# A change to a kernel

A Trainium2 kernel in Tile for eight cores. Each change is traced through the code before it is run; then its result is given, and at the end why.

## The inputs

From the reference program:

~~~python
D_MODEL = 2048
BATCH = 1
SEQ = 256
DEPTH = 1
DEC_BATCH = 1
DEC_SEQ = 256
PAST_LEN = 128
GRID_W = 64
NA_HEADS = 8
NA_HEAD_DIM = 128
NA_WIN_H = 8
NA_WIN_W = 16
MLA_HEADS = 8
Q_LORA = 512
KV_LORA = 512
NOPE_DIM = 128
ROPE_DIM = 64
V_DIM = 128
ROPE_BASE = 10000.0
Q_BLOCK = 128
N_EXPERTS = 16
EC_CAPACITY = 2
EXPERT_FF = 1024
EPS = 1e-6
NA_WIDTH = NA_HEADS * NA_HEAD_DIM
MLA_WIDTH = MLA_HEADS * V_DIM
MIX_WIDTH = NA_WIDTH + MLA_WIDTH
QK_DIM = NOPE_DIM + ROPE_DIM
P_TOTAL = 3 * NA_WIDTH + Q_LORA + KV_LORA + ROPE_DIM
SPLITS = (NA_WIDTH, 2 * NA_WIDTH, 3 * NA_WIDTH, 3 * NA_WIDTH + Q_LORA, 3 * NA_WIDTH + Q_LORA + KV_LORA)
kernel_name = 'hymba_na_mla_expert_choice_encoder'
_drawn_inputs = setup_float32
def setup_float32(seed: int = 0) -> dict:
    key = jax.random.key(0)
    ks = jax.random.split(key, 24)
    f32 = jnp.float32
    L = DEPTH
    def nrm(k, shape, fan_in):
        return jax.random.normal(k, shape, f32) * (fan_in ** -0.5)
    def gain(k, shape):
        return 1.0 + 0.05 * jax.random.normal(k, shape, f32)
    return {
        'x_prompt': jax.random.normal(ks[0], (BATCH, SEQ, D_MODEL), f32),
        'x_sample': jax.random.normal(ks[1], (DEC_BATCH, DEC_SEQ, D_MODEL), f32),
        'norm1_g': gain(ks[2], (L, D_MODEL)),
        'w_in': nrm(ks[3], (L, D_MODEL, P_TOTAL), D_MODEL),
        'na_q_norm': gain(ks[4], (L, NA_HEAD_DIM)),
        'na_k_norm': gain(ks[5], (L, NA_HEAD_DIM)),
        'na_rpb': 0.02 * jax.random.normal(ks[6], (L, NA_HEADS, 2 * NA_WIN_H - 1, 2 * NA_WIN_W - 1), f32),
        'q_a_norm': gain(ks[7], (L, Q_LORA)),
        'w_q_up': nrm(ks[8], (L, Q_LORA, MLA_HEADS * QK_DIM), Q_LORA),
        'kv_a_norm': gain(ks[9], (L, KV_LORA)),
        'w_kv_up': nrm(ks[10], (L, KV_LORA, MLA_HEADS * (NOPE_DIM + V_DIM)), KV_LORA),
        'mla_qn_norm': gain(ks[11], (L, NOPE_DIM)),
        'mla_qr_norm': gain(ks[12], (L, ROPE_DIM)),
        'mla_kn_norm': gain(ks[13], (L, NOPE_DIM)),
        'mla_kr_norm': gain(ks[14], (L, ROPE_DIM)),
        'na_out_norm': gain(ks[15], (L, NA_WIDTH)),
        'mla_out_norm': gain(ks[16], (L, MLA_WIDTH)),
        'w_out': nrm(ks[17], (L, MIX_WIDTH, D_MODEL), MIX_WIDTH),
        'norm2_g': gain(ks[18], (L, D_MODEL)),
        'w_router': nrm(ks[19], (L, D_MODEL, N_EXPERTS), D_MODEL),
        'w_gate': nrm(ks[20], (L, N_EXPERTS, D_MODEL, EXPERT_FF), D_MODEL),
        'w_up': nrm(ks[21], (L, N_EXPERTS, D_MODEL, EXPERT_FF), D_MODEL),
        'w_down': nrm(ks[22], (L, N_EXPERTS, EXPERT_FF, D_MODEL), EXPERT_FF),
    }
def setup_float32(seed=0):
    import zlib
    import numpy as np
    out = dict(_drawn_inputs(seed))
    spreads = {}
    factors = {'na_rpb': 3.702,
     'mla_qr_norm': 3.684,
     'mla_kr_norm': 3.103,
     'mla_qn_norm': 4.958,
     'mla_kn_norm': 4.629,
     'norm2_g': 2.785}
    for name, (base, spread) in spreads.items():
        noise = np.random.default_rng([zlib.crc32(name.encode()), seed]).standard_normal(out[name].shape)
        drawn = base * np.exp(spread * noise) if base else spread * noise
        out[name] = __import__('jax').numpy.asarray(drawn.astype(out[name].dtype))
    for name, factor in factors.items():
        out[name] = (out[name] * factor).astype(out[name].dtype)
    return out
def setup_inputs():
    return {k: jnp.asarray(v).astype(jnp.bfloat16) for k, v in setup_float32(0).items()}
~~~

## The kernel

This version passes the check below.

~~~python
import numpy as np
from concourse import bass, mybir
CORES = ("core_a", "core_b", "hbm")
F32 = mybir.dt.float32
BF = mybir.dt.bfloat16
F16 = mybir.dt.float16
F32R = mybir.dt.float32r
ACT = mybir.ActivationFunctionType
ALU = mybir.AluOpType
AX = mybir.AxisListType
EPS = 1e-6
GROUPS = [list(range(8))]
KB = 1024
N_C = 15
CHUNK_AT = ([134 + 4 * i for i in range(N_C)] + [54 + 4 * i for i in range(7)] + [82 + 4 * i for i in range(9)]
            + [34, 38] + [42, 46, 50] + [0, 4, 8, 12])
def input_shard_spec():
    return {
        "na_rpb": (None, CORES, None, None),
        "q_a_norm": (None, ("core_b", "hbm")),
        "kv_a_norm": (None, ("core_b", "hbm")),
        "w_q_up": (None, None, CORES),
        "w_kv_up": (None, None, CORES),
        "na_out_norm": (None, CORES),
        "mla_out_norm": (None, CORES),
        "w_out": (None, None, CORES),
        "w_gate": (None, CORES, None, None),
        "w_up": (None, CORES, None, None),
        "w_down": (None, CORES, None, None),
    }
def _tables():
    i = np.arange(256)
    inv = (1.0 / (np.float32(10000.0) ** (np.arange(16, dtype=np.float32) / np.float32(16)))).astype(np.float32)
    ar = (i // 64).astype(np.float32)[:, None] * inv
    ac = (i % 64).astype(np.float32)[:, None] * inv
    tab = np.zeros((128, 256), np.float32)
    for d in range(64):
        a = ar if d < 32 else ac
        j = d % 16
        tab[d] = np.cos(a[:, j])
        tab[64 + d] = np.sin(a[:, j]) * (-1.0 if d % 32 < 16 else 1.0)
    eye = np.eye(128, dtype=np.float32)
    dup = (np.arange(128)[:, None] % 64 == np.arange(128)[None, :] % 64).astype(np.float32)
    rsum = (np.arange(128)[:, None] % 16 == np.arange(16)[None, :]).astype(np.float32)
    slot = (np.arange(128) % 32 + 1).astype(np.float32)[:, None]
    return tab, eye, dup, rsum, slot
def kernel(tc, ins, outs):
    nc = tc.nc
    pid = nc.partition_id()
    tab, eye, dup, rsum, slot = _tables()
    iota = np.tile(np.arange(1, 33, dtype=np.float32)[None], (128, 1))
    half8 = np.zeros((128, 2), np.float32)
    half8[:4, 0] = 1 / 512.0
    half8[4:8, 1] = 1 / 512.0
    d_eye = nc.inline_tensor(eye, name="c_eye")
    cst = np.concatenate([tab, dup, rsum, slot, iota, half8], axis=1)
    d_cst = nc.inline_tensor(np.ascontiguousarray(cst), name="c_cst")
    own = np.zeros((8, 128, 72), np.float32)
    for c in range(8):
        own[c, :, 0] = float(c >= 4)
        own[c, :, 1:65] = tab[:, (c % 4) * 64:(c % 4) * 64 + 64]
        for sx in range(2):
            for e in range(2):
                own[c, sx * 32 + 2 * c + e, 65 + sx * 2 + e] = 1.0
    d_own = nc.inline_tensor(own.reshape(8 * 128, 72), name="c_own")
    from contextlib import ExitStack
    with ExitStack() as ctx:
        sb = ctx.enter_context(tc.tile_pool(name="sb", bufs=1))
        ar = ctx.enter_context(tc.tile_pool(name="ar", bufs=1))
        wk = ctx.enter_context(tc.tile_pool(name="wk", bufs=3))
        def at(off, shape, dt, name, bufs=1):
            return ar.tile(shape, dt, name=name, tag=name, offset=int(off * KB), bufs=bufs)
        psp = ctx.enter_context(tc.tile_pool(name="ps", bufs=8, space=bass.MemoryType.PSUM))
        dr = ctx.enter_context(tc.tile_pool(name="dr", bufs=1, space=bass.MemoryType.DRAM))
        def ps(shape=(128, 512), dt=F32, name="ps"):
            return psp.tile(list(shape), dt, name=name, tag="ps")
        V, S, G, T = nc.vector, nc.scalar, nc.gpsimd, nc.tensor
        mm = T.matmul
        def rsq(out, in_, scale=1.0, bias=0.0):
            S.activation(out=out, in_=in_, func=ACT.Ln, scale=scale, bias=bias)
            S.activation(out=out, in_=out, func=ACT.Exp, scale=-0.5)
        S.preload_act_table_set("natural_log_exp_and_others")
        DEP = mybir.DependencyInfo(mybir.DependencyClass.Sync, mybir.DependencyReason.DATA)
        ORD = mybir.DependencyInfo(mybir.DependencyClass.NoSync, mybir.DependencyReason.DATA)
        pin = tc.keep_in_program_order
        win = ins["w_in"][0].rearrange("(k p) n -> p k n", p=128)
        wl = at(54, [128, 16, 128], BF, "wl")
        wpe = at(74, [128, 16, 64], BF, "wpe")
        wqkv = at(34, [128, 3, 16, 128], BF, "wqkv")
        x = at(178, [128, 4, 2048], BF, "x")
        eyef = sb.tile([128, 128], F32, name="eyef")
        gre = sb.tile([18, 128], BF, name="gre")
        grr = sb.tile([2, 128], BF, name="grr")
        grn = sb.tile([22, 128], BF, name="grn")
        S.dma_start(out=gre[0:16], in_=ins["norm1_g"][0].rearrange("(k p) -> k p", p=128))
        G.dma_start(out=eyef[:], in_=d_eye[:, :])
        nc.sync.dma_start(out=wl[:], in_=win[:, :, bass.ds(pid * 128 + 3072, 128)])
        S.dma_start(out=gre[16:17], in_=ins["q_a_norm"][0:1, :])
        S.dma_start(out=gre[17:18], in_=ins["kv_a_norm"][0:1, :])
        S.dma_start(out=grr[0:1, 0:64], in_=ins["mla_qr_norm"][0:1, :])
        S.dma_start(out=grr[1:2, 0:64], in_=ins["mla_kr_norm"][0:1, :])
        for s, k in enumerate(("x_prompt", "x_sample")):
            xv = ins[k][0].rearrange("(t p) d -> p t d", p=128)
            for t in range(2):
                nc.sync.dma_start(out=x[:, 2 * s + t], in_=xv[:, t])
        eyeb = sb.tile([128, 128], BF, name="eyeb")
        V.tensor_copy(out=eyeb[:], in_=eyef[:])
        eyeh = sb.tile([128, 128], F16, name="eyeh")
        V.tensor_copy(out=eyeh[:], in_=eyef[:])
        owt = sb.tile([128, 72], F32, name="owt")
        G.dma_start(out=owt[:], in_=d_own[bass.ds(pid * 128, 128), :])
        cstt = sb.tile([128, 435], F32, name="cstt")
        G.dma_start(out=cstt[:], in_=d_cst[:, :])
        rpbb = at(91.5, [64, 15, 31], BF, "rpbb")
        G.dma_start(out=rpbb[:], in_=ins["na_rpb"][0].rearrange("o a b -> o (a b)").to_broadcast([64, 465]).rearrange("o (a b) -> o a b", b=31))
        flg, tabo = owt[:, 0:1], owt[:, 1:65]
        esel = owt[0:48, 65:69].rearrange("p (s e) -> p s e", s=2)
        tabt, dupt, rsumt = cstt[:, 0:256], cstt[:, 256:384], cstt[:, 384:400]
        slott, iotat, half8t = cstt[:, 400:401], cstt[:, 401:433], cstt[0:8, 433:435]
        nc.sync.dma_start(out=wpe[:], in_=win[:, :, 4096:4160])
        for i in range(3):
            nc.sync.dma_start(out=wqkv[:, i], in_=win[:, :, bass.ds(pid * 128 + 1024 * i, 128)])
        for r, n in ((16, "na_q_norm"), (17, "na_k_norm"), (18, "mla_qn_norm"), (19, "mla_kn_norm"),
                     (20, "na_out_norm"), (21, "mla_out_norm")):
            G.dma_start(out=grn[r:r + 1], in_=ins[n][0:1, :])
        G.dma_start(out=grn[0:16], in_=ins["norm2_g"][0].rearrange("(k p) -> k p", p=128))
        rp = at(94.5, [64, 7, 128], BF, "rp")
        G.memset(rp[:], 0.0)
        G.tensor_copy(out=rp[:, :, 48:79], in_=rpbb[:, 4:11])
        dscr = dr.tile([64 * 896], BF, name="dscr")
        nc.sync.dma_start(out=dscr[:].rearrange("(a b) -> a b", a=64), in_=rp[:].rearrange("p a b -> p (a b)"))
        wq = at(82, [128, 4, 192], BF, "wq")
        nc.sync.dma_start(out=wq[:], in_=ins["w_q_up"][0].rearrange("(k p) n -> p k n", p=128))
        wkv = at(83.5, [128, 4, 256], BF, "wkv")
        nc.sync.dma_start(out=wkv[:], in_=ins["w_kv_up"][0].rearrange("(k p) n -> p k n", p=128))
        bias = at(90.5, [128, 2, 4, 64], BF, "bias")
        for rq in range(4):
            base = (3 - rq) * 128 + 63
            src = bass.AP(tensor=dscr[:].tensor, offset=dscr[:].offset + base, ap=[[895, 64], [128, 4], [1, 64]])
            nc.sync.dma_start(out=bias[(rq % 2) * 64:(rq % 2) * 64 + 64, rq // 2], in_=src)
        wo = at(46, [128, 16, 256], BF, "wo")
        wr = sb.tile([128, 2, 16], BF, name="wr")
        g2o = sb.tile([128, 2], BF, name="g2o")
        onesb = sb.tile([128, 128], BF, name="onesb")
        V.memset(onesb[:], 1.0)
        onesf = sb.tile([128, 128], F32, name="onesf")
        V.memset(onesf[:], 1.0)
        c8 = sb.tile([8, 128], F32, name="c8")
        V.memset(c8[:], 1.0 / 1024)
        wge = [ins["w_gate"][0, e].rearrange("(k p) f -> p k f", p=128) for e in range(2)]
        wue = [ins["w_up"][0, e].rearrange("(k p) f -> p k f", p=128) for e in range(2)]
        wde = [ins["w_down"][0, e].rearrange("(k p) f -> p k f", p=128) for e in range(2)]
        order = [(src[e][:, kq * 2:kq * 2 + 2]) for src in (wge, wue) for kq in range(8) for e in range(2)]
        order += [wde[e][:, kq:kq + 1] for kq in range(8) for e in range(2)]
        stream = []
        prev = []
        def push(count):
            for _ in range(count):
                n = len(stream)
                if n >= len(order):
                    return
                src = order[n]
                t = ar.tile([128, 2048], BF, name="wch", tag="wch%d" % n, offset=CHUNK_AT[n % len(CHUNK_AT)] * KB)
                i = nc.sync.dma_start(out=t[:].rearrange("p (k f) -> p k f", f=src.shape[2]), in_=src)
                if len(prev) >= 2:
                    tc.add_manual_dep(i.ins, prev[-2].ins.name, DEP, reason="pace")
                if prev:
                    tc.add_manual_dep(i.ins, prev[-1].ins.name, ORD, reason="order")
                prev.append(i)
                stream.append(t)
        gsw = grr[:, 64:128].rearrange("o (a b c) -> o a b c", a=2, b=2)
        gsr = grr[:, 0:64].rearrange("o (a b c) -> o a b c", a=2, b=2)
        g1c = sb.tile([128, 18], F32, name="g1c")
        g1b = g1c[:, 0:16].unsqueeze(2).to_broadcast([128, 16, 128])
        g1b6 = g1c[:, 0:16].unsqueeze(2).to_broadcast([128, 16, 64])
        lhi = wl
        llo = at(58, [128, 16, 128], BF, "llo")
        gl = sb.tile([128, 1], F32, name="gl")
        ssq = sb.tile([128, 4], F32, name="ssq")
        junk = at(70, [128, 2048], BF, "junk")
        xT = at(0, [128, 16, 512], BF, "xT")
        grc = sb.tile([128, 2], F32, name="grc")
        tk = sb.tile([128, 64], F32, name="tk")
        phi = at(62, [128, 16, 128], BF, "phi")
        plo = at(66, [128, 16, 128], BF, "plo")
        payf = at(78, [128, 512], F32, "payf")
        pay = payf[:].bitcast(BF)
        lfs = {}
        def lf_mul(i):
            lfs[i] = at(118, [128, 4, 128], F32, "f5", 2)
            V.tensor_tensor(out=lfs[i][:], in0=wl[:, 4 * i:4 * i + 4], in1=g1b[:, 4 * i:4 * i + 4], op=ALU.mult)
            S.copy(out=lhi[:, 4 * i:4 * i + 4], in_=lfs[i][:])
        def lf_lo(i):
            V.tensor_tensor(out=llo[:, 4 * i:4 * i + 4], in0=lfs[i][:], in1=lhi[:, 4 * i:4 * i + 4], op=ALU.subtract)
        xps = {}
        def x_tr(t):
            for h in range(2):
                p = ps((128, 8, 128), BF)
                for kk in range(8):
                    T.transpose(p[:, kk], x[:, t, (h * 8 + kk) * 128:(h * 8 + kk + 1) * 128], eyeb[:])
                xps[t, h] = p
        def x_ev(t):
            S.copy(out=xT[:, 0:8, t * 128:(t + 1) * 128], in_=xps[t, 0][:])
            V.tensor_copy(out=xT[:, 8:16, t * 128:(t + 1) * 128], in_=xps[t, 1][:])
        def pf_mul(i):
            lfs[i] = at(118, [128, 8, 64], F32, "f5", 2)
            ks = slice(8 * i, 8 * i + 8)
            V.tensor_tensor(out=lfs[i][:], in0=wpe[:, ks], in1=g1b6[:, ks], op=ALU.mult)
            S.copy(out=phi[:, ks, 0:64], in_=lfs[i][:])
        def pf_lo(i):
            ks = slice(8 * i, 8 * i + 8)
            V.tensor_tensor(out=plo[:, ks, 0:64], in0=lfs[i][:], in1=phi[:, ks, 0:64], op=ALU.subtract)
        lat_ps = [ps((128, 256)) for _ in range(2)]
        def lat(s, hl):
            w = (lhi, llo)[hl]
            for k in range(16):
                mm(lat_ps[s][:], lhsT=w[:, k], rhs=xT[:, k, s * 256:(s + 1) * 256],
                   start=hl == 0 and k == 0, stop=hl == 1 and k == 15)
        def payload(s):
            a = slice(s * 256, (s + 1) * 256)
            b = slice(512 + s * 256, 512 + (s + 1) * 256)
            V.tensor_scalar(out=pay[:, a], in0=lat_ps[s][:], scalar1=gl[:], scalar2=None, op0=ALU.mult)
            V.scalar_tensor_tensor(out=pay[:, b], in0=lat_ps[s][:], scalar=gl[:], in1=pay[:, a], op0=ALU.mult, op1=ALU.subtract)
        E3 = {mybir.EngineType.PE, mybir.EngineType.DVE, mybir.EngineType.Activation}
        with tc.manual_schedule(engines=E3):
            p = ps((128, 18), BF)
            T.transpose(p[:], gre[:], eyeb[:18, :18])
            V.tensor_copy(out=g1c[:], in_=p[:])
            lf_mul(0)
            lf_mul(1)
            lf_lo(0)
            x_tr(0)
            x_tr(1)
            x_tr(2)
            lf_mul(2)
            lf_lo(1)
            x_ev(0)
            lf_mul(3)
            x_ev(1)
            lf_lo(2)
            lf_lo(3)
            for t in range(2):
                S.activation(out=junk[:], in_=x[:, t], func=ACT.Square, accum_out=ssq[:, t:t + 1])
            lat(0, 0)
            x_tr(3)
            lat(0, 1)
            x_ev(2)
            x_ev(3)
            lat(1, 0)
            lat(1, 1)
            for b in range(2):
                V.tensor_copy(out=gsw[:, :, b], in_=gsr[:, :, 1 - b])
            pf_mul(0)
            pf_mul(1)
            pf_lo(0)
            pf_lo(1)
            V.tensor_tensor(out=gl[:], in0=g1c[:, 17:18], in1=g1c[:, 16:17], op=ALU.subtract)
            V.scalar_tensor_tensor(out=gl[:], in0=gl[:], scalar=flg, in1=g1c[:, 16:17], op0=ALU.mult, op1=ALU.add)
            payload(0)
            for i in range(2):
                for t in (phi, plo):
                    tv = t[:, 8 * i:8 * i + 8].rearrange("p k (h a b c) -> p k h a b c", h=2, a=2, b=2)
                    for b in range(2):
                        for a in range(2):
                            G.tensor_copy(out=tv[:, :, 1, a, b], in_=tv[:, :, 0, a, 1 - b])
            xTo = at(76, [128, 16, 64], BF, "xTo")
            V.tensor_copy(out=xTo[:], in_=xT[:, :, bass.ds(pid * 64, 64)])
            gw = wqkv[:].bitcast(F16)
            def gw_act(i, ks):
                for k in ks:
                    S.activation(out=gw[:, i, k], in_=wqkv[:, i, k], func=ACT.Copy, scale=g1c[:, k:k + 1])
            gw_act(0, range(16))
            payload(1)
            lsq = at(122, [128, 512], BF, "b5", 2)
            for s in range(2):
                S.activation(out=lsq[:, s * 256:(s + 1) * 256], in_=lat_ps[s][:], func=ACT.Square)
            p = ps((128, 2), BF)
            T.transpose(p[:], grr[:], eyeb[:2, :2])
            V.tensor_copy(out=grc[:], in_=p[:])
            V.tensor_scalar(out=tk[:], in0=tabo, scalar1=grc[:, 1:2], scalar2=None, op0=ALU.mult)
            kp = ps((128, 64))
            n = 0
            for w in (phi, plo):
                for k in range(16):
                    mm(kp[:], lhsT=w[:, k], rhs=xTo[:, k], start=n == 0, stop=n == 31)
                    n += 1
            p = ps((1, 512))
            mm(p[:], lhsT=onesb[:, 0:1], rhs=lsq[:], start=True, stop=True)
            pay2 = at(112.5, [1, 512], F32, "pay2")
            S.copy(out=pay2[:], in_=p[:])
            S.activation(out=junk[:], in_=x[:, 3], func=ACT.Square, accum_out=ssq[:, 3:4])
            kpt = sb.tile([128, 64], F32, name="kpt")
            V.tensor_tensor(out=kpt[:], in0=kp[:], in1=tk[:], op=ALU.mult)
            kps = sb.tile([64, 64], F32, name="kps")
            S.activation(out=kps[:], in_=kp[0:64], func=ACT.Square, scale=0.125)
            for t in range(2, 4):
                S.activation(out=junk[:], in_=x[:, t], func=ACT.Square, accum_out=ssq[:, t:t + 1])
            for i in (1, 2):
                V.tensor_tensor(out=gw[:, i], in0=wqkv[:, i], in1=g1b, op=ALU.mult)
            raws, qk, sqs = [], [], []
            def na_proj(i):
                raw = ps()
                for k in range(16):
                    mm(raw[:], lhsT=gw[:, i, k], rhs=xT[:, k], start=k == 0, stop=k == 15)
                raws.append(raw)
            na_proj(0)
            na_proj(1)
            ms1 = sb.tile([128, 4], F32, name="ms1")
            V.tensor_scalar(out=ms1[:], in0=ssq[:], scalar1=1.0 / 2048, scalar2=EPS, op0=ALU.mult, op1=ALU.add)
            p = ps((1, 512))
            for t in range(4):
                mm(p[:, t * 128:(t + 1) * 128], lhsT=ms1[:, t:t + 1], rhs=eyef[:], start=True, stop=True)
            eps1 = at(114.5, [1, 512], BF, "eps1")
            V.tensor_scalar(out=eps1[:], in0=p[:], scalar1=EPS, scalar2=None, op0=ALU.mult)
            eps1o = sb.tile([1, 64], BF, name="eps1o")
            V.tensor_copy(out=eps1o[:], in_=eps1[:, bass.ds(pid * 64, 64)])
            kd = ps((128, 64))
            mm(kd[:], lhsT=dupt, rhs=kpt[:], start=True, stop=True)
            pvT = ps()
            for k in range(16):
                mm(pvT[:], lhsT=gw[:, 2, k], rhs=xT[:, k], start=k == 0, stop=k == 15)
            km = ps((128, 64))
            mm(km[:], lhsT=onesf[0:64, :], rhs=kps[:], start=True, stop=False)
            mm(km[:], lhsT=onesb[0:1, :], rhs=eps1o[:], start=False, stop=True)
            kr = sb.tile([128, 64], F32, name="kr")
            rsq(kr[:], km[:])
            r1 = sb.tile([128, 4], F32, name="r1")
            rsq(r1[:], ms1[:])
            vT = at(118, [128, 512], F32, "f5", 2)
            V.tensor_copy(out=vT[:], in_=pvT[:])
            kpay = at(80, [128, 64], F32, "kpay")
            V.tensor_tensor(out=kpay[:], in0=kd[:], in1=kr[:], op=ALU.mult)
        lallf = at(16, [128, 8, 512], F32, "lall")
        lall = lallf[:].bitcast(BF)
        kall = at(32, [128, 8, 64], F32, "kall")
        lss = at(110.5, [8, 512], F32, "lss")
        with tc.collective(replica_groups=GROUPS, shared_outs=[lallf[:], lss[:], kall[:]], sems=3) as cc:
            i0 = cc.remote_dma_broadcast_einops(lallf[:], payf[:], remote_sem=cc.sems[0], repeat="R p f -> S p R f")
            i1 = cc.remote_dma_broadcast_einops(lss[:], pay2[:], remote_sem=cc.sems[1], repeat="R p f -> S (R p) f")
            i2 = cc.remote_dma_broadcast_einops(kall[:], kpay[:], remote_sem=cc.sems[2], repeat="R p f -> S p R f")
            cc.wait_inc(cc.sems[0], i0, acquire=[lallf[:]])
            cc.wait_inc(cc.sems[1], i1, acquire=[lss[:]])
            cc.wait_inc(cc.sems[2], i2, acquire=[kall[:]])
        xres = sb.tile([128, 2, 512], BF, name="xres")
        pin(G.tensor_copy(out=xres[:], in_=xT[:, bass.ds(pid * 2, 2), :]))
        gc = sb.tile([128, 22], F32, name="gc")
        p = ps((128, 22), BF)
        pin(T.transpose(p[:], grn[:], eyeb[:22, :22]))
        pin(V.tensor_copy(out=gc[:], in_=p[:]))
        tq = sb.tile([128, 256], F32, name="tq")
        pin(G.tensor_scalar(out=tq[:], in0=tabt, scalar1=grc[:, 0:1], scalar2=None, op0=ALU.mult))
        half8b = sb.tile([8, 2], BF, name="half8b")
        pin(V.tensor_copy(out=half8b[:], in_=half8t))
        eselb = sb.tile([48, 2, 2], BF, name="eselb")
        pin(V.tensor_copy(out=eselb[:], in_=esel))
        onesr = sb.tile([128, 128], F32R, name="onesr")
        pin(V.tensor_copy(out=onesr[:], in_=onesf[:]))
        for h in range(2):
            b = bias[h * 64:h * 64 + 64].rearrange("p q r c -> p (q r) c")
            pin(G.affine_select(out=b[:, :, 0:48], in_=b[:, :, 0:48], pattern=[[0, 8], [1, 48]], compare_op=ALU.is_ge,
                            fill=-1e30, base=8, channel_multiplier=-1))
            pin(G.affine_select(out=b[:, :, 16:64], in_=b[:, :, 16:64], pattern=[[0, 8], [-1, 48]], compare_op=ALU.is_ge,
                            fill=-1e30, base=7 - 16, channel_multiplier=1))
        wqp = at(85.5, [128, 4, 128], BF, "wqp")
        pin(G.tensor_copy(out=wqp[:, :, 0:64], in_=wq[:, :, 128:192]))
        wv = wqp[:].rearrange("p k (h a b c) -> p k h a b c", h=2, a=2, b=2)
        for b in range(2):
            for a in range(2):
                pin(G.tensor_copy(out=wv[:, :, 1, a, b], in_=wv[:, :, 0, a, 1 - b]))
        push(N_C)
        nc.sync.dma_start(out=wo[:], in_=ins["w_out"][0].rearrange("(k p) n -> p k n", p=128))
        nc.sync.dma_start(out=wr[:], in_=ins["w_router"][0, bass.ds(pid * 256, 256), :].rearrange("(h p) e -> p h e", p=128))
        nc.sync.dma_start(out=g2o[:], in_=ins["norm2_g"][0, bass.ds(pid * 256, 256)].rearrange("(h p) -> p h", p=128))
        push(7)
        def nsq(raw, dt, scale, K=128):
            sq = at(92.5 if dt == BF else 94.5, [K, 512], dt, "sqb" if dt == BF else "sqf", 2)
            S.activation(out=sq[:], in_=raw[0:K], func=ACT.Square, scale=scale)
            return sq
        def nmm(sq, ones, epsrow, K=128):
            m = ps()
            mm(m[:], lhsT=ones[0:K, :], rhs=sq[:], start=True, stop=False)
            mm(m[:], lhsT=onesb[0:1, :], rhs=epsrow[:], start=False, stop=True)
            return m
        def nrr(m):
            rr = at(98.5, [128, 512], F32, "rr", 2)
            rsq(rr[:], m[:])
            return rr
        def nfin(raw, gain, rr, out):
            V.scalar_tensor_tensor(out=out, in0=raw[:], scalar=gain, in1=rr[:], op0=ALU.mult, op1=ALU.mult)
        def soft(sp, biased, scale):
            nm = wk.tile([128, 2], F32, name="nm", tag="nm")
            e = at(108.5, [128, 2, 256], F16, "e", 2)
            sm = wk.tile([128, 2], F32, name="sm", tag="sm")
            if biased:
                sc = at(102.5, [128, 2, 256], F32, "sc", 2)
                V.scalar_tensor_tensor(out=sc[:], in0=sp[:], scalar=scale, in1=bias[:].rearrange("p q r c -> p q (r c)"),
                                       op0=ALU.mult, op1=ALU.add)
                V.tensor_reduce(out=nm[:], in_=sc[:], axis=AX.X, op=ALU.max, negate=True)
                src, k = sc, 1.0
            else:
                V.tensor_reduce(out=nm[:], in_=sp[:], axis=AX.X, op=ALU.max, negate=True)
                V.tensor_scalar(out=nm[:], in0=nm[:], scalar1=scale, scalar2=None, op0=ALU.mult)
                src, k = sp, scale
            for q in range(2):
                S.activation(out=e[:, q], in_=src[:, q], func=ACT.Exp, bias=nm[:, q:q + 1], scale=k, accum_out=sm[:, q:q + 1])
            V.reciprocal(out=sm[:], in_=sm[:])
            for q in range(2):
                V.tensor_scalar(out=e[:, q], in0=e[:, q], scalar1=sm[:, q:q + 1], scalar2=None, op0=ALU.mult)
            return e
        def trans(e):
            tp = ps((128, 2, 2, 128), F16)
            for q in range(2):
                for kt in range(2):
                    T.transpose(tp[:, kt, q], e[:, q, kt * 128:(kt + 1) * 128], eyeh[:])
            pT = at(106.5, [128, 2, 256], F16, "pT", 2)
            V.tensor_copy(out=pT[:], in_=tp[:].rearrange("p a q c -> p a (q c)"))
            return pT
        def pv_mm(op, vt, pT, s):
            for kt in range(2):
                mm(op[:, s * 256:(s + 1) * 256], lhsT=vt[:, 2 * s + kt], rhs=pT[:, kt], start=kt == 0, stop=kt == 1)
        def o_fin(op, gcol, o_sb, ssrow):
            sq = at(122, [128, 512], BF, "b5", 2)
            S.activation(out=sq[:], in_=op[:], func=ACT.Square)
            V.tensor_scalar(out=o_sb, in0=op[:], scalar1=gcol, scalar2=None, op0=ALU.mult)
            p = ps((1, 512))
            mm(p[:], lhsT=onesb[:, 0:1], rhs=sq[:], start=True, stop=True)
            S.copy(out=ssrow, in_=p[:])
        def up(wts, base):
            out = ps()
            n = 0
            for k in range(4):
                for h in range(2):
                    mm(out[:], lhsT=wts(k), rhs=lall[:, base + k, h * 512:(h + 1) * 512], start=n == 0, stop=n == 7)
                    n += 1
            return out
        ona = at(124, [128, 512], F16, "ona")
        omla = at(125, [128, 512], F16, "omla")
        ossn = at(126, [1, 512], F32, "ossn")
        ossm = at(128, [1, 512], F32, "ossm")
        ossall = [at(130 + 2 * i, [8, 512], F32, "ossall%d" % i) for i in range(2)]
        with tc.manual_schedule(engines={mybir.EngineType.PE}):
            for i in range(2):
                sqs.append(nsq(raws[i], BF, 128 ** -0.5))
            for i in range(2):
                m = nmm(sqs[i], onesb, eps1)
                o = at(87.5 + i, [128, 512], F16, "qkna%d" % i)
                nfin(raws[i], gc[:, 16 + i:17 + i], nrr(m), o[:])
                qk.append(o)
            lssb = sb.tile([8, 512], BF, name="lssb")
            V.tensor_copy(out=lssb[:], in_=lss[:])
            qn = up(lambda k: wq[:, k, 0:128], 0)
            sq_qn = nsq(qn, F32R, 128 ** -0.5)
            eps2 = []
            for i in range(2):
                D = ps((1, 512))
                mm(D[:], lhsT=half8b[:, i:i + 1], rhs=lssb[:], start=True, stop=False)
                mm(D[:], lhsT=onesb[0:1, 0:1], rhs=eps1[:], start=False, stop=True)
                ee = at(115.5 + i, [1, 512], BF, "eps2%d" % i)
                V.tensor_scalar(out=ee[:], in0=D[:], scalar1=EPS, scalar2=None, op0=ALU.mult)
                eps2.append(ee)
            vna = at(89.5, [128, 4, 128], F16, "vna")
            pv = ps((128, 4, 128))
            for t in range(4):
                T.transpose(pv[:, t], vT[:, t * 128:(t + 1) * 128], eyef[:])
            es = []
            for s in range(2):
                sp = ps((128, 2, 256))
                for q in range(2):
                    t = 2 * s + q
                    mm(sp[:, q], lhsT=qk[0][:, t * 128:(t + 1) * 128], rhs=qk[1][:, s * 256:(s + 1) * 256], start=True, stop=True)
                es.append(soft(sp, True, 128 ** -0.5))
            for t in range(4):
                S.activation(out=vna[:, t], in_=pv[:, t], func=ACT.Copy, scale=r1[:, t:t + 1])
            kn = up(lambda k: wkv[:, k, 0:128], 4)
            sq_kn = nsq(kn, F32R, 128 ** -0.5)
            qkT = at(34, [128, 2, 512], F32, "qkT")
            qkP = at(38, [128, 2, 512], F32, "qkP")
            G.tensor_copy(out=qkP[:, 1].rearrange("p (r i) -> p r i", r=8), in_=kall[:])
            nfin(qn, gc[:, 18:19], nrr(nmm(sq_qn, onesr, eps2[0])), qkT[:, 0])
            qp = up(lambda k: wqp[:, k], 0)
            sq_qp = nsq(qp, F32R, 0.125, 64)
            nfin(kn, gc[:, 19:20], nrr(nmm(sq_kn, onesr, eps2[1])), qkT[:, 1])
            opn = ps()
            pv_mm(opn, vna, trans(es[0]), 0)
            qpr = nrr(nmm(sq_qp, onesr, eps2[0], 64))
            qpt = at(118, [128, 512], F32, "f5", 2)
            V.tensor_tensor(out=qpt[:].rearrange("p (s i) -> p s i", s=2), in0=qp[:].rearrange("p (s i) -> p s i", s=2),
                            in1=tq[:].unsqueeze(1).to_broadcast([128, 2, 256]), op=ALU.mult)
            V.tensor_tensor(out=qkP[:, 0], in0=qpt[:], in1=qpr[:], op=ALU.mult)
            pv_mm(opn, vna, trans(es[1]), 1)
            o_fin(opn, gc[:, 20:21], ona[:], ossn[:])
            Dv = ps((128, 4))
            for t in range(4):
                mm(Dv[:, t:t + 1], lhsT=lss[:, t * 128:(t + 1) * 128], rhs=half8t[:, 1:2], start=True, stop=True)
            rkv = sb.tile([128, 4], F32, name="rkv")
            V.scalar_tensor_tensor(out=rkv[:], in0=ms1[:], scalar=EPS, in1=Dv[:], op0=ALU.mult, op1=ALU.add)
            rsq(rkv[:], rkv[:])
            vm = at(86.5, [128, 4, 128], F16, "vm")
            pvm = ps((128, 4, 128))
            def vm_mm(t):
                n = 0
                for k in range(4):
                    for h in range(2):
                        mm(pvm[:, t], lhsT=lall[:, 4 + k, h * 512 + t * 128:h * 512 + (t + 1) * 128], rhs=wkv[:, k, 128:256],
                           start=n == 0, stop=n == 7)
                        n += 1
                S.activation(out=vm[:, t], in_=pvm[:, t], func=ACT.Copy, scale=rkv[:, t:t + 1])
            vm_mm(0)
            vm_mm(1)
            es = []
            for s in range(2):
                sp = ps((128, 2, 256))
                for q in range(2):
                    t = 2 * s + q
                    ks = slice(s * 256, (s + 1) * 256)
                    mm(sp[:, q], lhsT=qkT[:, 0, t * 128:(t + 1) * 128], rhs=qkT[:, 1, ks], start=True, stop=False)
                    mm(sp[:, q], lhsT=qkP[:, 0, t * 128:(t + 1) * 128], rhs=qkP[:, 1, ks], start=False, stop=True)
                es.append(soft(sp, False, 192 ** -0.5))
            vm_mm(2)
            vm_mm(3)
            opm = ps()
            for s in range(2):
                pv_mm(opm, vm, trans(es[s]), s)
            o_fin(opm, gc[:, 21:22], omla[:], ossm[:])
        oall = [at(8 * i, [128, 8, 512], F16, "oall%d" % i) for i in range(2)]
        rns = []
        for i, (o_, ss_) in enumerate(((ona, ossn), (omla, ossm))):
            with tc.collective(replica_groups=GROUPS, shared_outs=[oall[i][:], ossall[i][:]], sems=2) as cc:
                i1 = cc.remote_dma_broadcast_einops(ossall[i][:], ss_[:], remote_sem=cc.sems[1], repeat="R p f -> S (R p) f")
                i0 = cc.remote_dma_broadcast_einops(oall[i][:], o_[:], remote_sem=cc.sems[0], repeat="R p f -> S p R f")
                cc.wait_inc(cc.sems[0], i0, acquire=[oall[i][:]])
                cc.wait_inc(cc.sems[1], i1, acquire=[ossall[i][:]])
        push(11)
        wr2 = sb.tile([128, 2, 16], F32, name="wr2")
        pin(G.tensor_tensor(out=wr2[:], in0=wr[:], in1=g2o[:].unsqueeze(2).to_broadcast([128, 2, 16]), op=ALU.mult))
        tA = at(42, [128, 2, 512], F32, "tA")
        hT = at(20, [128, 2, 512], F32, "hT")
        hTb = at(24, [128, 2, 512], BF, "hTb")
        g2f = sb.tile([128, 2], F32, name="g2f")
        pin(G.tensor_copy(out=g2f[:], in_=g2o[:]))
        lp = ps((16, 512))
        hs = ps((1, 512))
        with tc.manual_schedule(engines={mybir.EngineType.PE}):
            for i in range(2):
                acc = []
                if i == 1:
                    m = ps()
                    mm(m[:], lhsT=c8[:], rhs=ossall[i][:], start=True, stop=True)
                for h in range(2):
                    a = ps()
                    for k in range(8):
                        mm(a[:], lhsT=wo[:, i * 8 + k, h * 128:(h + 1) * 128], rhs=oall[i][:, k], start=k == 0, stop=k == 7)
                    acc.append(a)
                    if i == 0 and h == 0:
                        m = ps()
                        mm(m[:], lhsT=c8[:], rhs=ossall[i][:], start=True, stop=True)
                rn = at(18, [128, 512], F32, "rn%d" % i)
                V.tensor_scalar(out=rn[:], in0=m[:], scalar1=EPS, scalar2=None, op0=ALU.add)
                rsq(rn[:], rn[:])
                for h in range(2):
                    t1 = at(118, [128, 512], F32, "f5", 2)
                    V.tensor_tensor(out=t1[:], in0=acc[h][:], in1=rn[:], op=ALU.mult)
                    if i == 0:
                        G.tensor_tensor(out=tA[:, h], in0=t1[:], in1=xres[:, h], op=ALU.add)
                    else:
                        V.tensor_tensor(out=hT[:, h], in0=t1[:], in1=tA[:, h], op=ALU.add)
            hTg = at(118, [128, 2, 512], BF, "f5", 2)
            for h in range(2):
                hsq = at(122, [128, 512], BF, "b5", 2)
                S.activation(out=hsq[:], in_=hT[:, h], func=ACT.Square)
                S.activation(out=hTg[:, h], in_=hT[:, h], func=ACT.Copy, scale=g2f[:, h:h + 1])
                G.tensor_copy(out=hTb[:, h], in_=hT[:, h])
                mm(lp[:], lhsT=wr2[:, h], rhs=hT[:, h], start=h == 0, stop=h == 1)
                mm(hs[:], lhsT=onesb[:, 0:1], rhs=hsq[:], start=h == 0, stop=h == 1)
        lpay = at(28, [16, 512], F32, "lpay")
        V.tensor_copy(out=lpay[:], in_=lp[:])
        hpay = at(30, [1, 512], F32, "hpay")
        S.copy(out=hpay[:], in_=hs[:])
        hown = at(26, [128, 4, 256], BF, "hown")
        hp = ps((128, 4, 256), BF)
        for t in range(4):
            for h in range(2):
                T.transpose(hp[:, t, h * 128:(h + 1) * 128], hTg[:, h, t * 128:(t + 1) * 128], eyeb[:])
        S.copy(out=hown[:], in_=hp[:])
        lpall = at(32, [128, 512], F32, "lpall")
        hsall = at(16, [8, 512], F32, "hsall")
        hall = at(0, [128, 8, 1024], BF, "hall")
        with tc.collective(replica_groups=GROUPS, shared_outs=[lpall[:], hsall[:], hall[:]], sems=3) as cc:
            i0 = cc.remote_dma_broadcast_einops(lpall[:], lpay[:], remote_sem=cc.sems[0], repeat="R p f -> S (R p) f")
            i1 = cc.remote_dma_broadcast_einops(hsall[:], hpay[:], remote_sem=cc.sems[1], repeat="R p f -> S (R p) f")
            i2 = cc.remote_dma_broadcast_einops(hall[:], hown[:].rearrange("p a f -> p (a f)"), remote_sem=cc.sems[2], repeat="R p f -> S p R f")
            cc.wait_inc(cc.sems[0], i0, acquire=[lpall[:]])
            cc.wait_inc(cc.sems[1], i1, acquire=[hsall[:]])
            cc.wait_inc(cc.sems[2], i2, acquire=[hall[:]])
        push(3)
        affT = at(20, [48, 256], F32, "affT")
        G.memset(affT[:], 0.0)
        sbf = at(18, [128, 4, 2, 2, 32], BF, "sbf")
        G.memset(sbf[:], 0.0)
        lg_ps = ps((128, 4, 17))
        for t in range(4):
            sl = slice(t * 128, (t + 1) * 128)
            mm(lg_ps[:, t, 0:16], lhsT=lpall[:, sl], rhs=rsumt, start=True, stop=True)
            mm(lg_ps[:, t, 16:17], lhsT=hsall[:, sl], rhs=onesf[0:8, 0:1], start=True, stop=True)
        r2 = sb.tile([128, 4], F32, name="r2")
        V.tensor_scalar(out=r2[:], in0=lg_ps[:, :, 16], scalar1=1.0 / 2048, scalar2=EPS, op0=ALU.mult, op1=ALU.add)
        rsq(r2[:], r2[:])
        aff = sb.tile([128, 4, 16], F32, name="aff")
        V.tensor_tensor(out=aff[:], in0=lg_ps[:, :, 0:16], in1=r2[:].unsqueeze(2).to_broadcast([128, 4, 16]), op=ALU.mult)
        mx = sb.tile([128, 4], F32, name="mx")
        V.tensor_reduce(out=mx[:], in_=aff[:], axis=AX.X, op=ALU.max)
        V.tensor_tensor(out=aff[:], in0=aff[:], in1=mx[:].unsqueeze(2).to_broadcast([128, 4, 16]), op=ALU.subtract)
        last_exp = S.activation(out=aff[:], in_=aff[:], func=ACT.Exp)
        pre = S.preload_act_table_set("silu_and_others")
        tc.add_manual_dep(pre.ins, last_exp.ins.name, ORD, reason="order")
        V.tensor_reduce(out=mx[:], in_=aff[:], axis=AX.X, op=ALU.add)
        V.reciprocal(out=mx[:], in_=mx[:])
        V.tensor_tensor(out=aff[:], in0=aff[:], in1=mx[:].unsqueeze(2).to_broadcast([128, 4, 16]), op=ALU.mult)
        at_ps = ps((48, 256))
        for t in range(4):
            s, q = t // 2, t % 2
            mm(at_ps[s * 32:s * 32 + 16, q * 128:(q + 1) * 128], lhsT=aff[:, t], rhs=eyef[:], start=True, stop=True)
        for s in range(2):
            (S.copy if s else V.tensor_copy)(out=affT[s * 32:s * 32 + 16], in_=at_ps[s * 32:s * 32 + 16])
        work = at(21, [48, 256], F32, "work")
        cur = affT
        m8 = sb.tile([48, 8], F32, name="m8")
        for it in range(4):
            V.max(out=m8[:], in_=cur[:])
            V.match_replace(out=work[:], in_to_replace=m8[:], in_values=cur[:], imm_value=-1.0)
            cur = work
        mask = at(22, [48, 256], F32, "mask")
        V.tensor_scalar(out=mask[:], in0=work[:], scalar1=-1.0, scalar2=None, op0=ALU.is_equal)
        posf = at(23, [48, 256], F32, "posf")
        V.tensor_tensor_scan(out=posf[:], data0=mask[:], data1=mask[:], initial=0.0, op0=ALU.add, op1=ALU.bypass)
        posb = sb.tile([48, 256], BF, name="posb")
        V.tensor_tensor(out=posb[:], in0=posf[:], in1=mask[:], op=ALU.mult)
        posd = dr.tile([48 * 256], BF, name="posd")
        G.dma_start(out=posd[:].rearrange("(a b) -> a b", a=48), in_=posb[:])
        ow_ps = ps((128, 4, 2))
        for t in range(4):
            s, q = t // 2, t % 2
            mm(ow_ps[:, t], lhsT=posb[:, q * 128:(q + 1) * 128], rhs=eselb[:, s], start=True, stop=True)
        ow = sb.tile([128, 4, 2], F32, name="ow")
        V.tensor_copy(out=ow[:], in_=ow_ps[:])
        for s in range(2):
            V.tensor_tensor(out=sbf[:, 2 * s:2 * s + 2, :, s], in0=iotat.unsqueeze(1).unsqueeze(1).to_broadcast([128, 2, 2, 32]),
                            in1=ow[:, 2 * s:2 * s + 2].unsqueeze(3).to_broadcast([128, 2, 2, 32]), op=ALU.is_equal)
        xeT = at(30, [128, 16, 128], BF, "xeT")
        for k4 in range(4):
            p = ps((128, 4, 128))
            for kk in range(4):
                k = k4 * 4 + kk
                for s in range(2):
                    for q in range(2):
                        t = 2 * s + q
                        o = t * 256 + (k % 2) * 128
                        mm(p[:, kk].rearrange("p (e s j) -> p e s j", e=2, s=2)[:, :, s], lhsT=hall[:, k // 2, o:o + 128], rhs=sbf[:, t, :, s],
                           start=q == 0, stop=q == 1)
            (S.copy if k4 % 2 else V.tensor_copy)(out=xeT[:, k4 * 4:k4 * 4 + 4], in_=p[:])
        push(4)
        gu = [[ps() for _ in range(2)] for _ in range(2)]
        def gu_mm(m, kq, nhs):
            ch = stream[m * 16 + kq * 2:m * 16 + kq * 2 + 2]
            for kk in range(2):
                k = kq * 2 + kk
                for nh in nhs:
                    for e in range(2):
                        mm(gu[m][nh][e * 64:(e + 1) * 64], lhsT=xeT[:, k, e * 64:(e + 1) * 64],
                           rhs=ch[e][:, kk * 1024 + nh * 512:kk * 1024 + (nh + 1) * 512], start=k == 0, stop=k == 15)
        hid = at(26, [128, 1024], BF, "hid")
        hidT = at(22, [128, 8, 128], BF, "hidT")
        def hid_mul(nh):
            V.scalar_tensor_tensor(out=hid[:, nh * 512:(nh + 1) * 512], in0=gu[1][nh][:], scalar=slv[:, 0:1], in1=sgs[nh][:],
                                   op0=ALU.mult, op1=ALU.mult)
        def hid_tr(nh):
            p = ps((128, 4, 128), BF)
            for kk in range(4):
                T.transpose(p[:, kk], hid[:, (nh * 4 + kk) * 128:(nh * 4 + kk + 1) * 128], eyeb[:])
            (V.tensor_copy if nh else S.copy)(out=hidT[:, nh * 4:nh * 4 + 4], in_=p[:])
        for kq in range(8):
            gu_mm(0, kq, (0, 1))
            push(2)
            if kq == 1:
                sf = at(28, [128, 4, 128], F32, "sf")
                G.tensor_copy(out=sf[:], in_=sbf[:].rearrange("p t e s j -> p t (e s j)"))
                og_ps = ps((128, 4, 2))
                for t in range(4):
                    s, q = t // 2, t % 2
                    mm(og_ps[:, t], lhsT=affT[:, q * 128:(q + 1) * 128], rhs=esel[:, s], start=True, stop=True)
                rg = sb.tile([128, 4, 3], F32, name="rg")
                V.tensor_copy(out=rg[:, :, 0], in_=r2[:])
                V.tensor_copy(out=rg[:, :, 1:3], in_=og_ps[:])
                sl_ps = ps((128, 3))
                for t in range(4):
                    mm(sl_ps[:], lhsT=sf[:, t], rhs=rg[:, t], start=t == 0, stop=t == 3)
                slv = sb.tile([128, 2], F32, name="slv")
                V.tensor_copy(out=slv[:, 0:1], in_=sl_ps[:, 0:1])
                V.tensor_copy(out=slv[0:64, 1:2], in_=sl_ps[0:64, 1:2])
                V.tensor_copy(out=slv[64:128, 1:2], in_=sl_ps[64:128, 2:3])
        sgs = []
        for nh in range(2):
            sg = at(118, [128, 512], F32, "f5", 2)
            S.activation(out=sg[:], in_=gu[0][nh][:], func=ACT.Silu, scale=slv[:, 0:1])
            sgs.append(sg)
        with tc.manual_schedule(engines={mybir.EngineType.PE}):
            for kq in range(8):
                gu_mm(1, kq, (0,))
            hid_mul(0)
            for kq in range(8):
                gu_mm(1, kq, (1,))
                if kq == 5:
                    hid_tr(0)
            hid_mul(1)
            dn = [ps() for _ in range(4)]
            ye = at(70, [128, 8, 256], BF, "ye")
            def dn_mm(k, n4):
                ch = stream[32 + k * 2:34 + k * 2]
                for e in range(2):
                    mm(dn[n4][e * 64:(e + 1) * 64], lhsT=hidT[:, k, e * 64:(e + 1) * 64],
                       rhs=ch[e][:, n4 * 512:(n4 + 1) * 512], start=k == 0, stop=k == 7)
            for k in range(5):
                if k == 3:
                    hid_tr(1)
                for n4 in range(4):
                    dn_mm(k, n4)
            for n4 in range(4):
                for k in range(5, 8):
                    dn_mm(k, n4)
                o = ye[:, n4 * 2:n4 * 2 + 2].rearrange("p a b -> p (a b)")
                if n4 % 2 == 0:
                    V.tensor_scalar(out=o, in0=dn[n4][:], scalar1=slv[:, 1:2], scalar2=None, op0=ALU.mult)
                else:
                    S.activation(out=o, in_=dn[n4][:], func=ACT.Copy, scale=slv[:, 1:2])
        P = at(54, [128, 8, 2, 256], BF, "P")
        G.memset(P[:], 0.0)
        pbc = at(62, [128, 8, 256], BF, "pbc")
        for el in range(2):
            for s in range(2):
                a = el * 64 + s * 32
                src = bass.AP(tensor=posd[:].tensor, offset=posd[:].offset + (s * 32 + el) * 256, ap=[[0, 32], [512, 8], [1, 256]])
                i_ = G.dma_start(out=pbc[a:a + 32], in_=src)
                tc.add_manual_dep(i_.ins, prev[-2].ins.name, DEP, reason="late")
                V.tensor_scalar(out=P[a:a + 32, :, s], in0=pbc[a:a + 32], scalar1=slott[a:a + 32], scalar2=None, op0=ALU.is_equal)
        yall = at(74, [128, 8, 256], BF, "yall")
        with tc.collective(replica_groups=GROUPS, shared_outs=[yall[:]], sems=1) as cc:
            i0 = cc.remote_dma_broadcast_einops(yall[:], ye[:], remote_sem=cc.sems[0], rearrange="R p S f -> S p R f")
            cc.wait_inc(cc.sems[0], i0, acquire=[yall[:]])
        oown = at(78, [128, 4, 256], BF, "oown")
        fin = [ps((128, 256)) for _ in range(4)]
        for t in range(4):
            for h in range(2):
                mm(fin[t][:, h * 128:(h + 1) * 128], lhsT=hTb[:, h, t * 128:(t + 1) * 128], rhs=eyeb[:], start=h == 0, stop=False)
        for t in range(4):
            for R in range(8):
                mm(fin[t][:], lhsT=P[:, R, t // 2, (t % 2) * 128:(t % 2) * 128 + 128], rhs=yall[:, R], start=False, stop=R == 7)
            (S.copy if t % 2 else V.tensor_copy)(out=oown[:, t], in_=fin[t][:])
        oat = [at(82 + 4 * t, [128, 8, 256], BF, "oat%d" % t) for t in range(4)]
        with tc.collective(replica_groups=GROUPS, shared_outs=[o[:] for o in oat], sems=4) as cc:
            for t in range(4):
                i0 = cc.remote_dma_broadcast_einops(oat[t][:], oown[:, t], remote_sem=cc.sems[t], repeat="R p f -> S p R f")
                cc.wait_inc(cc.sems[t], i0, acquire=[oat[t][:]])
        for t in range(4):
            dst = outs[t // 2][0, (t % 2) * 128:(t % 2) * 128 + 128, :].rearrange("p (r f) -> p r f", r=8)
            (nc.sync if t % 2 else nc.scalar).dma_start(out=dst, in_=oat[t][:])
~~~

## The check

Each version is built for the chip and then run in the instruction-level simulator with its race detector on. The run must end, and the outputs must be finite and agree with the reference within bounds. A version can fail by a data race, a semaphore race, a deadlock, NaN or inf, wrong values, a read of memory that it has not written, or a refusal by the build. The simulator fills memory that was never written with NaN and refuses most reads of bytes that still belong to an earlier tile. Tile gives a tile its slot at its first write; tiles of one tag take their slots in the order in which the code first writes them, while other ready work may be reordered; a deadlock over slots is found when the kernel is built. The race detector takes semaphore waits and drains, with what follows from them, as order. Queue order serves between TensorE's matmuls and transposes, except in the row-tile case below; on another engine it does not order a compute instruction's write after an earlier compute instruction's read, whatever the distance. It also counts as data races, when nothing orders them, two engines on one PSUM bank and 32-partition quadrant, reads included; two matmuls from different row tiles of one tiling mode into one bank and quadrant; and two Pool instructions in which different Q7 cores both read or both write the same 16 partitions, the cores being counted from each operand's start partition. A wait on an engine's compute instruction covers its earlier compute instructions. Most reads of SBUF or PSUM bytes last written under another tensor's name are refused, padding included.

## Change 1, to the kernel above

~~~diff
--- before.py
+++ after.py
@@ -1,4 +1,6 @@
 import numpy as np
+from concourse.libnrt import PhysicalAddress, logical_to_physical_core_id
+from concourse.kernels.custom_comms.operand import get_peer_info
 from concourse import bass, mybir
 CORES = ("core_a", "core_b", "hbm")
 F32 = mybir.dt.float32
@@ -28,6 +30,10 @@
         "w_up": (None, CORES, None, None),
         "w_down": (None, CORES, None, None),
     }
+def _core(arm, logical):
+    return PhysicalAddress.from_phys(logical_to_physical_core_id(logical, arm.node_id_4), node_id=arm.pa.node_id)
+def _route(arm, src, dst):
+    return get_peer_info(_core(arm, src), _core(arm, dst))
 def _tables():
     i = np.arange(256)
     inv = (1.0 / (np.float32(10000.0) ** (np.arange(16, dtype=np.float32) / np.float32(16)))).astype(np.float32)
@@ -757,9 +763,16 @@
             (S.copy if t % 2 else V.tensor_copy)(out=oown[:, t], in_=fin[t][:])
         oat = [at(82 + 4 * t, [128, 8, 256], BF, "oat%d" % t) for t in range(4)]
         with tc.collective(replica_groups=GROUPS, shared_outs=[o[:] for o in oat], sems=4) as cc:
-            for t in range(4):
-                i0 = cc.remote_dma_broadcast_einops(oat[t][:], oown[:, t], remote_sem=cc.sems[t], repeat="R p f -> S p R f")
-                cc.wait_inc(cc.sems[t], i0, acquire=[oat[t][:]])
-        for t in range(4):
-            dst = outs[t // 2][0, (t % 2) * 128:(t % 2) * 128 + 128, :].rearrange("p (r f) -> p r f", r=8)
-            (nc.sync if t % 2 else nc.scalar).dma_start(out=dst, in_=oat[t][:])
+            for arm in tc.SwitchCoreId([mybir.EngineType.Pool, mybir.EngineType.SP, mybir.EngineType.Activation]):
+                rank = arm.logical % 8
+                base = arm.logical - rank
+                to = _route(arm, arm.logical, base)
+                for t in range(4):
+                    cc.remote_dma(oat[t][:, rank], oown[:, t], remote_sem=cc.sems[t], pid=to.peer_pid,
+                                  routing_id=to.peer_routing_id, dma_engine_mask=to.peer_dma_mask)
+                if rank == 0:
+                    total = sum(bin(_route(arm, base + r, base).peer_dma_mask).count("1") for r in range(8))
+                    for t in range(4):
+                        cc.wait_inc(cc.sems[t], total, acquire=[oat[t][:]])
+                        dst = outs[t // 2][0, (t % 2) * 128:(t % 2) * 128 + 128, :].rearrange("p (r f) -> p r f", r=8)
+                        (nc.sync if t % 2 else nc.scalar).dma_start(out=dst, in_=oat[t][:])
~~~

### Trace

1. The diff, hunk by hunk.
 - Imports: adds `PhysicalAddress`, `logical_to_physical_core_id` and `get_peer_info`. No buffers are touched.
 - Helpers: `_core(arm, logical)` builds a physical address, and `_route(arm, src, dst)` returns the peer's pid, routing id and DMA mask.
 - Last collective: four `remote_dma_broadcast_einops` calls become `cc.remote_dma` calls inside `for arm in tc.SwitchCoreId([Pool, SP, Activation])`. They touch `oat[0..3]` at offsets 82, 86, 90 and 94 KiB, `oown` at 78 KiB, and `cc.sems[0..3]`.
 - Waits and output stores: `cc.wait_inc(...)` and the store to `outs` move under `if rank == 0`. The waited value changes from the broadcast's return value `i0` to a computed `total`.

2. Arms and targets. `rank = arm.logical % 8` and `base = arm.logical - rank`. For logical 0, rank is 0, base is 0 and the route is 0 to 0. For logical 3, rank is 3, base is 0 and the route is 3 to 0. For logical 7, rank is 7, base is 0 and the route is 7 to 0. `GROUPS = [list(range(8))]` is one group, so every send ends at core 0. No other core is a destination.

3. Shapes and bytes. The destination `oat[t][:, rank]` is a slice of `[128, 8, 256]`, so `[128, 256]` in bf16. The source `oown[:, t]` is `[128, 256]` in bf16 as well. Per partition each send moves 512 bytes. Rank 0 fills bytes 0 to 511 of the 4096-byte row, rank 3 fills 1536 to 2047, and rank 7 fills 3584 to 4095. The eight writes tile the row without overlap. Rank order also matches `rearrange("p (r f) -> p r f", r=8)`, since the owner of columns `r*256` is rank r, as for `wo` and `g2o`. The layout closes as correct on core 0.

4. Operand legality. `oown` and `oat` are both in SBUF, and the partition dimension is dim 0 in both slices, so no later dimension steps partitions. All three engines in the switch can issue DMAs; `remote_dma` names no PSUM operand. The imported helpers are outside the printed lines, so their signatures cannot be checked there. Nothing printed contradicts the calls.

5. Does the source exist before the send? `oown[:, t]` is written by `(S.copy if t % 2 else V.tensor_copy)(out=oown[:, t], in_=fin[t][:])`. For t = 0 and 2 VectorE writes it, and for t = 1 and 3 ScalarE does. The send reads the same tile under the same name, and Tile tracks that read after write into the arm. The switch is entered as a unit, so the sends may wait for more than their own t, which costs only time. This closes.

6. Semaphore counts. On core 0, `total` sums the bit counts of `_route(arm, base + r, base).peer_dma_mask` for r = 0 to 7, and each sender passes the mask from `_route(arm, arm.logical, base)`. For r = 3, the receiver computes route 3 to 0 and so does the sender. The two masks agree if the lookup depends only on the pair.
 - Could a send add 16 rather than one per engine? The Trainium skill's DMA page says each participating engine's last descriptor is a strongly ordered +1; on HWDGE the sequencer adds the remainder to 16, while SWDGE posts from all sixteen. How `remote_dma` treats a remote semaphore under a mask is not printed. The sum over mask bits matches one increment per selected engine; no line shows a shortfall. Each t has its own semaphore, so increments of different t cannot be mistaken for one another.
 - Can the threshold be met early? Under that count it equals every expected increment from all eight senders, including core 0's own. Eight DMAs share one semaphore, but the wait is for the full sum, so no partial combination reaches it.

7. Is the receive area free? Chunks 22 to 25 also sit at 82, 86, 90 and 94 KiB. They are read by `gu_mm(1, kq, ...)`, since 16 + 2·3 = 22. Those reads precede `fin` through `hid`, `dn`, `ye` and `yall` on the local core. For the remote core, `shared_outs=[o[:] for o in oat]` still declares all four receive tiles in the collective. The handshake inside it is not printed; its declaration is unchanged, and the destination tile is still covered. No race follows from the changed lines.

8. Core 0's tail. For t = 0: `wait_inc(cc.sems[0], total, acquire=[oat[0][:]])`, then `nc.scalar.dma_start` into `outs[0][0, 0:128]`. For t = 1: sync writes `outs[0][0, 128:256]`. For t = 3: sync writes `outs[1][0, 128:256]`. All 256 rows and 2048 columns of both outputs are written on core 0. Scalar and SP are both in the switch's engine list, so their DMAs are legal in the arm.

9. The other seven cores. On logical 3, the arm issues four sends and `if rank == 0` is false. No line then writes `outs` on that core: the old trailing loop `for t in range(4): dst = outs[...]` was removed from outside the collective, and no second store exists. Before the change each core stored all of `outs[0]` and `outs[1]`.
 - Could core 0's store serve the others? `outs` is the kernel's own argument on each core, and `oat` was broadcast so that each core could write its own full copy. Had the eight cores addressed one common tensor, the eight earlier unordered stores would have hit the same bytes. So the printed code treats the outputs as one copy per core, and no output shard specification assigns them to core 0.
 - On cores 1 to 7 both outputs are therefore never written, and memory never written holds NaN. Which copies the comparison reads is not printed; the stated condition is that the outputs be finite.

10. Hang on the senders? Cores 1 to 7 hold no `wait_inc` on `cc.sems`, and nothing increments those semaphores there, so they run past the arm. The removed waits cover `oat` on those cores, which nobody reads. No hang or read of stale bytes follows.

11. Weighing. The data path to core 0 closes in layout, ownership and count as printed. The fault met on every schedule is step 9: seven copies of both outputs lack any store. Behind it, less likely, stands the increment count of step 6, which would hang the waits on core 0 if `remote_dma` added fewer increments than `total` counts. The forecast is NaN in the unwritten outputs of the non-root cores, with a sizeable chance of a pass if only core 0's copy is compared.

Verdict before the run: it produces NaN or inf (chance of passing: 45 in 100).

### Result

The version passed the check.

## Why change 1 passed

A near version read memory that it had not written, or went out of bounds:

~~~text
concourse.bass_interp.WorkerFailure: Worker process crashed during simulation: 2 (exit code 1), 3 (exit code 1), 4 (exit code 1), 5 (exit code 1), 6 (exit code 1), 7 (exit code 1), 8 (exit code 1)
Worker 2 raised RuntimeError: Attempt to read data for sbuf tensor oat0_1519 (id: 209) accessed memory that's potentially conflicting with
- wch_910 (line 169, id: 139)
(The other workers' errors are in this exception's `raised`, and on stderr.)
~~~

From that version to this one:

~~~diff
--- before.py
+++ after.py
@@ -764,5 +764,5 @@
         oat = [at(82 + 4 * t, [128, 8, 256], BF, "oat%d" % t) for t in range(4)]
         with tc.collective(replica_groups=GROUPS, shared_outs=[o[:] for o in oat], sems=4) as cc:
-            for arm in tc.SwitchCoreId([mybir.EngineType.Pool]):
+            for arm in tc.SwitchCoreId([mybir.EngineType.Pool, mybir.EngineType.SP, mybir.EngineType.Activation]):
                 rank = arm.logical % 8
                 base = arm.logical - rank
@@ -775,5 +775,4 @@
                     for t in range(4):
                         cc.wait_inc(cc.sems[t], total, acquire=[oat[t][:]])
-        for t in range(4):
-            dst = outs[t // 2][0, (t % 2) * 128:(t % 2) * 128 + 128, :].rearrange("p (r f) -> p r f", r=8)
-            (nc.sync if t % 2 else nc.scalar).dma_start(out=dst, in_=oat[t][:])
+                        dst = outs[t // 2][0, (t % 2) * 128:(t % 2) * 128 + 128, :].rearrange("p (r f) -> p r f", r=8)
+                        (nc.sync if t % 2 else nc.scalar).dma_start(out=dst, in_=oat[t][:])
~~~

The place most easily broken is the read of `oat` on the seven cores that receive nothing. Every send uses the route from `arm.logical` to `base`, so only the core with `rank == 0` gets data. The stores are the only reads of `oat`, and they now stand under `if rank == 0:` behind `cc.wait_inc(cc.sems[t], total, acquire=[oat[t][:]])`. A dependent inside an arm waits for that arm's count, so core 0 stores after its eight arrivals, and the others never touch `oat`.

In the near version the stores followed the join, so every core ran them. A dependent there waits for the largest count over the arms, and the join pads the other arms up to it, so the seven cores passed the wait with no data in place. `oat0` lies at 82 KiB, where `CHUNK_AT` puts chunk 22, so the read met `wch_910`, as worker 2 reports. Workers 2 to 8 crashed and worker 1 is not listed, which fits cores 1 to 7 if workers count from one. Adding SP and Activation to the `SwitchCoreId` list lets both store queues act inside the arm.

Seven cores now store no output, and the pass shows that the check does not require their copies. The deciding rule, arm count against join count, is tool behaviour; the message confirms its effect.

On a chip. No chip run of this version is shown, and a pass in the simulator leaves that open.

The trace in hindsight. Step 9 went wrong. It saw correctly that `if rank == 0:` leaves `outs` unstored on seven cores, then concluded "the stated condition is that the outputs be finite", although its own line said that which copies are compared is not printed. Its argument that the eight earlier stores prove one required copy per core was an inference; that each core stored a full copy does not show that each copy is compared. Step 11 called the missing stores a fault on every schedule and built its forecast on that assumption, though it left a sizeable chance of a pass if only core 0's copy is compared.

Step 10 held the fact that decides the case, `oat` "which nobody reads" there, but did not ask what would happen were the stores after the join. It also described the other cores as left without increments; the join pads their slots. Step 11 spoke of waits on core 0 that would hang if fewer increments arrived than step 6 counts: `cc.wait_inc` itself executes nothing by default, and only the later stores, and the end of the kernel, wait for `total`. The pass bears out the count. Steps 3 and 7 recount correctly: 512 bytes per partition in each send, chunk 22 at 82 KiB.

To carry over. When a broadcast becomes a gather to one core, check that every read of the receive buffer sits in the arm of the core that receives: a wait met after the join can be satisfied by padding with no data delivered. Do not count unstored outputs on the other cores as a fault unless the check is known to compare them.
